# A change to a kernel

A Trainium2 kernel in raw Bass. Each change is traced through the code before it is run; then its result is given, and at the end why.

## The inputs

From the reference program:

~~~python
D_MODEL = 1024
BATCH = 1
SEQ = 128
DEPTH = 2
DEC_BATCH = 1
DEC_SEQ = 512
PAST_LEN = 128
GRID_W = 64
HEAD_DIM = 64
A_HEADS = 8
A_KV_HEADS = 2
B_HEADS = 8
NA_ROWS = 8
NA_COLS = 16
Q_BLOCK = 128
ROPE_THETA = 10000.0
D_INNER = 2 * D_MODEL
SSD_HEAD_DIM = 64
SSD_HEADS = D_INNER // SSD_HEAD_DIM
SSD_GROUPS = 4
SSD_STATE = 128
SSD_CONV = 5
SSD_CHUNK = 128
D_FF = 2816
N_MOD = 9
N_ATTN_LAYERS = (DEPTH + 1) // 2
N_SSD_LAYERS = DEPTH // 2
EPS = 1e-6
A_Q = A_HEADS * HEAD_DIM
A_KV = A_KV_HEADS * HEAD_DIM
B_W = B_HEADS * HEAD_DIM
ATTN_IN = A_Q + 2 * A_KV + 3 * B_W
ATTN_OUT = A_Q + B_W
SSD_BC = SSD_GROUPS * SSD_STATE
SSD_CONV_DIM = D_INNER + 2 * SSD_BC
SSD_IN = D_INNER + SSD_CONV_DIM + 2 * SSD_HEADS
kernel_name = "hybrid_flow_gqa_natten_ssd_macaron"
~~~

The reference program's inputs, by name, type and shape:

~~~text
x_prompt: float32 [1, 128, 1024]
x_sample: float32 [1, 512, 1024]
cache_attn_k: float32 [1, 1, 128, 2, 64]
cache_attn_v: float32 [1, 1, 128, 2, 64]
cache_na_k: float32 [1, 1, 128, 8, 64]
cache_na_v: float32 [1, 1, 128, 8, 64]
state_ssd_fwd: float32 [1, 1, 32, 64, 128]
state_ssd_bwd: float32 [1, 1, 32, 64, 128]
c: float32 [1, 1024]
c_ctx: float32 [1024]
w_mod: float32 [2, 1024, 9216]
b_mod: float32 [2, 9216]
norm_pre: float32 [2, 3, 1024]
norm_post: float32 [2, 3, 1024]
ffn_w_gate: float32 [2, 2, 1024, 2816]
ffn_w_up: float32 [2, 2, 1024, 2816]
ffn_w_down: float32 [2, 2, 2816, 1024]
attn_w_in: float32 [1, 1024, 2304]
attn_w_out: float32 [1, 1024, 1024]
attn_q_norm: float32 [1, 64]
attn_k_norm: float32 [1, 64]
na_rpb: float32 [1, 8, 15, 31]
ssd_w_in: float32 [1, 1024, 5184]
ssd_conv_w: float32 [1, 5, 3072]
ssd_conv_b: float32 [1, 3072]
ssd_dt_bias: float32 [1, 64]
ssd_a_log: float32 [1, 2, 32]
ssd_d: float32 [1, 32]
ssd_norm: float32 [1, 2048]
ssd_w_out: float32 [1, 2048, 1024]
~~~

## The kernel

This version passes the check below. Parts that the changes do not touch are left out, as marked.

~~~python
import concourse.bass as bass
from concourse import mybir
from contextlib import ExitStack
import numpy as np
F32 = mybir.dt.float32
F32R = mybir.dt.float32r
ACT = mybir.ActivationFunctionType
ALU = mybir.AluOpType
AXX = mybir.AxisListType.X
D = 1024
KD = D // 128
CTX, LAT = 128, 512
T = CTX + LAT
# ... lines 14 to 34 left out
class Phase:
    def __init__(self, name, s, N, nk, role, w, w0=0, freer="dve"):
        self.name, self.s, self.N, self.nk, self.role = name, s, N, nk, role
# ... lines 38 to 41 left out
def phases_of(s):
# ... lines 43 to 48 left out
    if s == 1:
        return [Phase("ain", s, 18, KD, "F", "ain"), Phase("aout", s, KD, KD, "L", "aout")]
# ... lines 51 to 54 left out
def units_of(phases):
    units = []
    for p in phases:
        p.u0 = len(units)
# ... lines 59 to 68 left out
        p.u1 = len(units)
    at, freed, tenant, events = 0, {"dve": 0, "act": 0}, {}, 0
    held = None
    for i, u in enumerate(units):
# ... lines 73 to 77 left out
        u.before = [tenant[b] for b in u.banks if b in tenant]
        for b in u.banks:
            tenant[b] = u
        if u.p.name in ("guA", "guB"):
            if u.n % 2 == 0:
                held = u
            else:
                freed["dve"] += 2 * len(u.hs)
                held.freed = u.freed = freed["dve"]
                held.event = u.event = events
                u.gate = held
                events += 1
        else:
            freed[u.p.freer] += len(u.hs)
            u.freed = freed[u.p.freer]
    return units
class Steps:
    def __init__(self, eng, sem):
        self.eng, self.sem, self.n = eng, sem, 0
    def __call__(self, ins):
        ins.then_inc(self.sem, 1)
        self.n += 1
    def wait(self):
        self.eng.wait_ge(self.sem, self.n)
GROUPS, GH = 4, 8
LATE = (4, 3, 2)
PREPASS = [(j, g) for g in range(GROUPS) for j in LATE]
ITEMS = [(j, g) for j in range(BLK) for g in range(GROUPS)]
STATES = [(j, g, 1) for j, g in PREPASS] + [(j, g, w) for j, g in ITEMS for w in ((0, 1) if j == 0 else (0,) if j < BLK - 1 else ())]
class Job:
    def __init__(self, i, kind, t, b):
        self.i, self.kind, self.t, self.b = i, kind, t, b
        na = kind in ("nc", "nl")
        self.tq, self.tk, self.to = (6 + t, 10 + t, 4 + t) if na else (t, 4, t)
        self.n = {"gc": CTX, "nc": CTX, "gl": T, "nl": 2 * WIN + CTX}[kind]
        self.tiles = [(h, j) for h in range(2) for j in range(self.n // 128)]
        self.groups = [self.tiles[q:q + 4] for q in range(0, len(self.tiles), 4)]
# ... lines 115 to 120 stand in the diff
        kinds += [("nc", t, 0)] + [("nl", t, b) for b in range(4)]
    jobs = [Job(i, *k) for i, k in enumerate(kinds)]
    n, tenant = 0, {}
    for job in jobs:
        job.g0 = n
        job.before = []
        for q in range(len(job.groups)):
            job.before.append(tenant.get(q))
            tenant[q] = n
            n += 1
        job.g1 = n
    return jobs
def build(nc, d, subs):
    phases = [p for s in subs for p in phases_of(s)]
    units = units_of(phases)
    by_name = {(p.name, p.s): p for p in phases}
    last_sub = subs[-1]
    def units_in(p):
        return units[p.u0:p.u1]
    h_event = {(u.p.name[2], u.p.s, u.n // 2, h): u.event
               for u in units if u.p.name in ("guA", "guB") for h in u.hs}
    mod_at, t = {}, FIRST_MODS
    for u in units:
        if not u.place[0] and u.p.name in ("guA", "guB", "dnA") and u.u > FIRST:
            mod_at[u.u] = list(range(t, min(2 * MT, t + (2 if u.p.name == "dnA" and u.p.s == 0 else 1))))
            t += len(mod_at[u.u])
    jobs = attention_jobs()
    z_units = [u for u in units if u.p.name in ("sz", "szB")]
    ctx = ExitStack()
    with ctx:
        def sb(name, shape, dt=F32):
            return ctx.enter_context(nc.sbuf_tensor(name, shape, dt))
        def sem(name):
            return ctx.enter_context(nc.semaphore(name))
        x = sb("x", [128, KD, T])
        M0 = (nc.sbuf_base + 31) // 32 * 32
        xh = sb("xh", [128, KD, T], F32R)
        xl = sb("xl", [128, KD, T], F32R)
# ... lines 159 to 186 left out
        ident, hones, rotm = cst[:, 0:128], cst[:, 128:256], cst[:, 256:384]
        pt = at("pt", [128, 18, T], 0)
# ... lines 189 to 192 left out
        vb = at("vb", [128, 512], 57856)
        vn = at("vn", [128, 8, 512], 59904)
# ... lines 195 to 234 left out
        third = (by_name["soutA", 4].u0 + 2) % SPLITS
# ... lines 236 to 254 left out
        P = ctx.enter_context(nc.psum_tensor("P", [128, 8, 512], F32))
# ... lines 256 to 272 left out
        lo_done = sem("lo_done")
        unit_done = sem("unit_done")
        freed = {"dve": sem("freed_dve"), "act": sem("freed_act")}
# ... lines 276 to 306 left out
        kv_out = sem("kv_out")
# ... lines 308 to 311 left out
        hq_norm = sem("hq_norm")
# ... lines 313 to 315 left out
        v_tr = sem("v_tr")
        v_cp = sem("v_cp")
# ... lines 318 to 320 left out
        p_done = sem("p_done")
        pn_done = sem("pn_done")
        tr_done = sem("tr_done")
        ptr_done = sem("ptr_done")
        pv_done = sem("pv_done")
        o_hi = sem("o_hi")
        o_done = sem("o_done")
# ... lines 328 to 393 left out
        def flat(s):
            return P[:, 2 * s:2 * s + 2, :].rearrange("p b c -> p (b c)")
# ... lines 396 to 410 left out
        def queries(ap, job):
            t0 = CTX + 128 * job.b if job.kind in ("gl", "nl") else 0
            return ap[:, t0:t0 + 128]
        PRE, POST = 0, 1
# ... lines 415 to 439 left out
        SIDES = (((0, 0, CTX), (1, CTX, C)), ((1, C, T),))
# ... lines 441 to 444 left out
        WHOLE = ((0, 0, CTX), (1, CTX, T))
# ... lines 446 to 449 left out
        def _(sp):
# ... lines 451 to 457 left out
            def load_unit(u):
                if u.u >= 2:
                    sp.wait_ge(lo_done, u.u - 1)
                sp.dma_start(raw[:, u.u % 2, 0:u.p.nk * 128], d[u.p.w][u.p.w0 + u.n]).then_inc(arrived[u.u % 2], 16)
            def load_first(k):
# ... lines 463 to 466 left out
                dst = mraw[:, :, :].rearrange("p a b -> p (a b)") if k == 6 else wfirst[:, k % 7, :]
                sp.dma_start(dst, d["wfirst"][k]).then_inc(first_in[k], 16)
# ... lines 469 to 477 left out
            for dst, src in ((bmod[:, :, :], d["bmod"]), (npre[:, :, :, :], d["npre"]),
                             (npost[:, :, :, :], d["npost"]), (cst[:, :], d["cst"])):
                sp.dma_start(dst, src).then_inc(in_sem, 16)
# ... lines 481 to 485 left out
            def attention_inputs(p):
                sp.wait_ge(unit_done, p.u0)
                for dst, src in ((gqk[:, :], d["gqk"]), (kc[:, :, :], d["kc"]),
                                 (vc[:, :], d["vc"]), (trig[:, :, :], d["trig"])):
                    sp.dma_start(dst, src).then_inc(attn_in, 16)
            def ssd_inputs(p):
                sp.wait_ge(unit_done, p.u0)
                sp.wait_ge(mod_mac, made(2 * MT))
                for dst, src in ((tri[:, :, :], d["tri"]), (cw[:, :, :], d["cw"]), (svec[:, :], d["svec"]), (scst[:, :], d["scst"])):
                    sp.dma_start(dst, src).then_inc(ssd_in, 16)
            def ssd_states(p):
                sp.wait_ge(unit_done, p.u0)
                sp.dma_start(sbw[:, 3, :], d["s0"][1]).then_inc(st_in, 16)
                sp.dma_start(sf[:, :], d["s0"][0]).then_inc(st_in, 16)
                sp.wait_ge(lo_done, p.u0 + 2)
# ... lines 501 to 513 left out
            for u in units:
                p = u.p
                if p.name == "aout" and u.u == p.u0 + 6:
                    sp.wait_ge(unit_done, p.u0 + 1)
                    load_conditions()
                if p.name == "soutA" and u.u == p.u0 + 2:
# ... lines 520 to 524 left out
                if p.name == "ain" and u.u == p.u0 + 8:
                    attention_inputs(p)
                if p.name == "sz" and u.u == p.u0 + 2:
# ... lines 528 to 539 left out
            sp.wait_ge(kv_out, 32)
            sp.wait_ge(out_sem, 16 * (1 + KD // 2))
        @block.gpsimd
        def _(pool):
# ... lines 544 to 551 left out
            def blocks(j, t):
                n = 2 * j + t
                if n == 0:
                    pool.wait_ge(rows_done, 2)
                    pool.wait_ge(unit_done, by_name["soutA", 4].u0)
# ... lines 557 to 618 left out
            for u in units:
# ... lines 620 to 626 left out
                if u.p.name == "sx" and u.u == u.p.u1 - 1:
                    scan()
        @block.scalar
        def _(act):
            def high(u):
# ... lines 632 to 634 left out
                n = u.p.nk * 128
                nc.scalar.copy(wh[:, u.u % SPLITS, 0:n], raw[:, u.u % 2, 0:n]).then_inc(hi_done, 1)
            def square(kind, s, h, k):
# ... lines 638 to 649 left out
                src = x if kind == PRE else ft
                nc.scalar.square(sq_slot(h, k), half(src[:, k, :], h)).then_inc(sq_done[h], 1)
# ... lines 652 to 661 left out
            def first_copy(k):
# ... lines 663 to 665 left out
                nc.scalar.copy(first_rows[:, k % 2, :], P[:, 6 + k % 2, 0:256]).then_inc(first_cp, 1)
            def first_shifted(k):
                for h in range(2):
                    act.wait_ge(t_done[h], k + 1)
                for c, t0, t1 in WHOLE:
                    nc.scalar.activation(xh[:, k, t0:t1], ft[:, k, t0:t1], ACT.Identity, bias=mod[:, k, c:c + 1]).then_inc(xh_done[c], 1)
# ... lines 672 to 682 left out
            def quad_copy(s, h):
                act.wait_ge(quad_sum[h], s)
                nc.scalar.copy(sq_slot(h, 1), norm_total(PRE, s, h)).then_inc(quad_cp[h], 1)
# ... lines 686 to 697 left out
            def shifted(s, h, k):
                act.wait_ge(t_done[h], KD * s + k + 1)
                for c, t0, t1 in SIDES[h]:
                    ins = nc.scalar.activation(xh[:, k, t0:t1], ft[:, k, t0:t1], ACT.Identity, bias=mod[:, SHIFT[s] + k, c:c + 1])
                ins.then_inc(xh_done[h], 1)
            def post_square(s, h, u, k):
                act.wait_ge(freed["dve"], u.freed)
                square(POST, s, h, k)
            def window0(s, i, last):
                if i:
                    post_square(s, 1, units[by_name[last].u0 + KD + i - 1], i - 1)
                else:
                    if s != 1:
                        nc.scalar.preload_act_table_set(LOG_EXP)
                    post_square(s, 0, units[by_name[last].u0 + KD - 1], KD - 1)
# ... lines 713 to 723 left out
            def window1(s, i, last):
                if i == 0:
                    post_square(s - 1, 1, units[by_name[last].u1 - 1], KD - 1)
# ... lines 727 to 737 left out
            def head_square(k):
                act.wait_ge(freed["dve"], units[by_name["ain", 1].u0 + AHEAD + k].freed)
                if k >= 2:
                    act.wait_ge(hq_sum, k - 1)
                nc.scalar.square(sqb[:, k % 2, :], pt[:, k, :]).then_inc(hq_sq, 1)
            def head_root(k):
                r = rsb[:, k % 2, :]
                act.wait_ge(hq_sum, k + 1)
                if k >= 2:
                    act.wait_ge(hq_norm, k - 1)
                nc.scalar.activation(two(r), P[:, 6:8, 0:C], ACT.Ln, bias=eps[:, 0:1], scale=1.0 / HD).then_inc(hq_log, 1)
                act.wait_ge(hq_log, k + 1)
                nc.scalar.activation(r, r, ACT.Exp, scale=-0.5).then_inc(hq_root, 1)
            def prepare(i):
                if i == 0:
                    head_square(0)
                if i < 5:
                    head_root(i)
                    if i < 4:
                        head_square(i + 1)
            def load_bias(t):
                act.dma_start(tb[t % 2][:, :], d["bias"][t]).then_inc(tb_in[t % 2], 16)
            def exps(job):
                i, q = job.i, job.i % 4
                if i >= 2:
                    act.wait_ge(tr_done, jobs[i - 2].g1)
                for h in range(2):
                    act.wait_ge(nm_done, maxima(job, h))
                    nc.scalar.activation(pb[:, i % 2, h, 0:job.n], score(job)[:, h, :], ACT.Exp, bias=st[:, 1, q, h:h + 1],
                                         scale=1.0 if job.kind[0] == "n" else HD ** -0.5,
                                         accum_out=st[:, 2, q, h:h + 1]).then_inc(p_done, 1)
            def shares(job):
                i, q = job.i, job.i % 4
                act.wait_ge(rc_done, i - 15)
                for h in range(2):
                    p = pb[:, i % 2, h, 0:job.n]
                    nc.scalar.activation(p, p, ACT.Copy, scale=st[:, 3, q, h:h + 1]).then_inc(pn_done, 1)
            def turn(job):
                i = job.i
                if i >= 2:
                    act.wait_ge(pv_done, i - 1)
                for q, group in enumerate(job.groups):
# ... lines 780 to 798 stand in the diff
                    if i < len(jobs):
# ... lines 800 to 807 stand in the diff
                if n == 20:
                    for i in range(4):
                        act.wait_ge(z_out[i], 16 * len(z_units[i::4]))
                act.wait_ge(conv_done, q + 3)
                nc.scalar.activation(xs[:, n, 0:CTX], cv[:, b, 0:CTX], ACT.Silu)
                nc.scalar.activation(xs[:, n, CTX:T], cv[:, b, CTX + 4:T + 4], ACT.Silu).then_inc(xs_done, 1)
            def decays(m):
                A = nc.scalar.activation
                if m == 0:
                    nc.scalar.preload_act_table_set(LOG_EXP)
                    act.wait_ge(sp_dve, 1)
                    A(ex[0:64, :], neg[0:64, :], ACT.Exp).then_inc(sp_act, 1)
                    act.wait_ge(sp_dve, 2)
                    A(sp_ln[0:64, :], up[0:64, :], ACT.Ln).then_inc(sp_act, 1)
                    act.wait_ge(ssd_in, 64)
                    A(arow, arow, ACT.Exp).then_inc(sp_act, 1)
                    nc.scalar.copy(identr, ident)
                    nc.scalar.copy(tmaskr, tmask)
                if m == 2:
                    act.wait_ge(dt_floor, 1)
                    A(lndt[:, :, :], lndt[:, :, :], ACT.Ln).then_inc(ln_done, 1)
                if m == 3:
                    act.wait_ge(dec_sum, 1)
                    A(wdt[:, :, :, :], P[:, 6, 0:320].rearrange("p (w j h) -> p w j h", w=2, j=BLK), ACT.Exp).then_inc(dec_exp, 1)
                    A(cd[:, :, :], P[:, 7, 0:320].rearrange("p (j h) -> p j h", j=BLK), ACT.Exp).then_inc(dec_exp, 1)
                if m == 4:
                    act.wait_ge(dec_sum, 2)
                    A(ec[:, :, :, :], P[:, 6, 0:320].rearrange("p (w j h) -> p w j h", w=2, j=BLK), ACT.Exp).then_inc(dec_exp, 1)
                if m in (5, 6):
                    act.wait_ge(rows_sum, m - 4)
                    if m == 6:
                        act.wait_ge(rows_done, 1)
                    nc.scalar.copy(hi_rows.bitcast(F32R), flat(3)[:, 0:T]).then_inc(rows_hi, 1)
            def scan():
                A = nc.scalar.activation
                act.wait_ge(xs_done, XT + BCT + 2)
                for g in range(GROUPS):
# ... lines 845 to 847 left out
                    nc.scalar.copy(btok[:, 0:128 * len(LATE)], P[:, 5, 0:128 * len(LATE)]).then_inc(b_cp, 1)
                def tokens_of(j):
                    act.wait_ge(b_tr, GROUPS + j + 1)
                    act.wait_ge(s_sum, sum(1 for x in STATES[len(PREPASS):] if x[0] < j) + len(PREPASS))
                    nc.scalar.copy(btok[:, :], P[:, 7, :]).then_inc(b_cp, 1)
# ... lines 853 to 866 left out
                for i in range(-1, len(ITEMS)):
                    nxt = i + 1
                    if nxt < len(ITEMS):
# ... lines 870 to 873 left out
                        nc.scalar.copy(xtok[:, nxt % 2, :], P[:, 2, :]).then_inc(x_cp, 1)
# ... lines 875 to 883 left out
                def high_y(f):
                    act.wait_ge(y_done, GROUPS * (BLK - 1) + f // 4 + 1)
                    act.wait_ge(off_done, len(ITEMS) - GROUPS)
                    nc.scalar.copy((xh if f < KD else yh)[:, f % KD, :], xs[:, f, :]).then_inc(y_high, 1)
# ... lines 888 to 912 left out
            for u in units:
# ... lines 914 to 919 left out
                if where == "L0" and i:
                    post_square(s, 0, units[p.u0 + i - 1], i - 1)
# ... lines 922 to 929 left out
                if s == 2 and p.name == "guA" and u.u == p.u0 + 2 * AHEAD:
# ... lines 931 to 938 left out
                elif p.name == "sx":
                    q, n = u.u - p.u0, u.n
# ... lines 941 to 943 left out
                    nc.scalar.copy(pad[:, b, 2:2 + CTX], acc(u)[:, 0, 0:CTX])
                    nc.scalar.copy(pad[:, b, CTX + 6:C + 6], acc(u)[:, 0, CTX:C])
                    nc.scalar.copy(pad[:, b, C + 6:T + 6], acc(u)[:, 1, :]).then_inc(pad_done, 1)
                    if q:
                        convolved(units[u.u - 1])
                    if u.u == p.u1 - 1:
                        convolved(u)
                elif p.name in ("sz", "szB"):
# ... lines 952 to 959 left out
                    nc.scalar.activation(z, acc(u), ACT.Silu).then_inc(freed["act"], len(u.hs))
                    act.wait_ge(freed["act"], u.freed)
# ... lines 962 to 965 left out
                if p.name == "sx" and u.u == p.u0:
                    decays(6)
                if p.name == "ain" and u.u == p.u1 - 1:
                    attention(p)
                if p.name == "sx" and u.u == p.u1 - 1:
# ... lines 971 to 975 left out
        def _(dve):
# ... lines 977 to 980 left out
            def low(u):
                dve.wait_ge(arrived[u.u % 2], 16 * (u.u // 2 + 1))
                dve.wait_ge(hi_done, u.u + 1)
                n = u.p.nk * 128
                V.tensor_tensor(wl[:, u.u % SPLITS, 0:n], raw[:, u.u % 2, 0:n],
                                wh[:, u.u % SPLITS, 0:n].bitcast(F32), ALU.subtract).then_inc(lo_done, 1)
# ... lines 987 to 1016 left out
            def lows(s, h, k):
                dve.wait_ge(xh_done[h], KD * s + k + 1)
                for c, t0, t1 in SIDES[h]:
                    ins = V.scalar_tensor_tensor(xl[:, k, t0:t1], ft[:, k, t0:t1], mod[:, SHIFT[s] + k, c:c + 1],
                                                 xh[:, k, t0:t1].bitcast(F32), ALU.add, ALU.subtract)
# ... lines 1022 to 1048 left out
            def mod_tile(t):
# ... lines 1050 to 1052 left out
                w, products = mraw[:, t % 2, :], nbuf[:, 0:D]
                for c in range(2):
                    if t == FIRST_MODS:
                        dve.wait_ge(silu_c, 4)
                    V.scalar_tensor_tensor(products if c == 0 else w, w, 1.0, sc[c][:, :], ALU.mult, ALU.mult,
                                           accum_out=mod[:, t, c:c + 1]).then_inc(mod_mac, 1)
            def head_norm(k):
                dve.wait_ge(attn_in, 16 * 4)
                dve.wait_ge(hq_root, k + 1)
                V.scalar_tensor_tensor(pt[:, k, :], pt[:, k, :], gqk[:, k // 4:k // 4 + 1], rsb[:, k % 2, :],
                                       ALU.mult, ALU.mult).then_inc(hq_norm, 1)
            def rope(k):
                dve.wait_ge(rot_done, k + 1)
                dve.wait_ge(hq_norm, k + 1)
                V.tensor_tensor(turned[:, :], P[:, 6, :], trig[:, 1, :], ALU.mult).then_inc(at_free, 1)
                me(V.tensor_tensor(pt[:, k, CTX:T], pt[:, k, CTX:T], trig[:, 0, :], ALU.mult))
                me.wait()
                dve.wait_ge(at_free, k + 1)
                V.tensor_tensor(pt[:, k, CTX:T], pt[:, k, CTX:T], turned[:, :], ALU.add).then_inc(roped, 1)
                dve.wait_ge(roped, k + 1)
            def prepare(i):
# ... lines 1074 to 1077 left out
                if i == 6:
                    dve.wait_ge(va_tr, 1)
                    V.tensor_copy(vt[:, :, :], flat(3)[:, 0:T].rearrange("p (b c) -> p b c", b=BLK)).then_inc(at_free, 1)
            def bias(job):
# ... lines 1082 to 1085 left out
                me(V.tensor_tensor(score(job)[:, :, 0:2 * WIN], score(job)[:, :, 0:2 * WIN], table, ALU.add))
# ... lines 1087 to 1102 left out
            def shares(job):
                i, q = job.i, job.i % 4
                dve.wait_ge(p_done, 2 * i + 2)
# ... lines 1106 to 1114 left out
            def take(job):
                i = job.i
                o = P[:, out_bank(job), 0:128]
                if job.kind == "nl":
                    o = o.rearrange("p (c r) -> p r c", r=8)
                    hi, lo = [grid(m[:, job.to, CTX:T])[:, :, 16 * job.b:16 * job.b + 16] for m in (xh, xl)]
                else:
                    hi, lo = [queries(m[:, job.to, :], job) for m in (xh, xl)]
                dve.wait_ge(pv_done, i + 1)
                V.tensor_copy(hi, o).then_inc(o_hi, 1)
                dve.wait_ge(o_hi, i + 1)
                V.tensor_tensor(lo, o, hi.bitcast(F32), ALU.subtract).then_inc(o_done, 1)
            def attention(p):
                for i in range(len(jobs) + 2):
                    if 1 <= i <= len(jobs):
                        shares(jobs[i - 1])
                    if i < len(jobs):
                        front(jobs[i])
                    if i >= 2:
                        take(jobs[i - 2])
                    if i + 1 < len(jobs) and jobs[i + 1].kind == "nl":
                        bias(jobs[i + 1])
                dve.wait_ge(kv_out, 32)
            def decays(m):
                if m == 0:
                    v, mx, e, u = dtr[0:64, :], sp_max[0:64, :], ex[0:64, :], up[0:64, :]
                    ng, ln = neg[0:64, :], sp_ln[0:64, :]
                    dve.wait_ge(freed["dve"], units[by_name["sdt", 4].u0].freed)
# ... lines 1143 to 1174 left out
                if m == 3:
                    dve.wait_ge(ln_done, 1)
                    for src, dst in ((da, cols_a), (lndt, cols_d)):
                        rows = dst.rearrange("p j (g w k h) -> p j g w k h", g=GROUPS, w=2, k=4)
                        heads = src[:, :, :].rearrange("p j (w g h) -> p j w g h", w=2, g=GROUPS)
                        for w in range(2):
                            for k in range(4):
                                if src is da or k >= 2:
                                    ins = V.tensor_scalar(rows[:, :, :, w, k, :], heads[:, :, w, :, :],
                                                          -1.0 if src is da and k >= 2 else 1.0, None, ALU.mult)
# ... lines 1185 to 1189 left out
                if m in (5, 6):
                    t = m - 5
                    rows, hi = rk_rows[:, t, :], hi_rows
                    dve.wait_ge(rows_hi, t + 1)
                    me(V.tensor_scalar(rows, flat(3)[:, 0:T], kmask[:, 0:1], None, ALU.mult))
                    me.wait()
                    me(V.scalar_tensor_tensor(rows, hi, kmask[:, 1:2], rows, ALU.mult, ALU.add))
# ... lines 1197 to 1200 left out
            def scan():
                heads = lambda ap: ap.rearrange("p (h q) -> p h q", h=GH)
                def weighted(n, src):
# ... lines 1204 to 1206 left out
                    V.tensor_tensor(heads(xw[:, n % 2, :]), heads(src), bc_last(wdt[:, w, j, GH * g:GH * g + GH], HD),
                                    ALU.mult).then_inc(xw_done, 1)
                def take(n):
# ... lines 1210 to 1219 left out
                    if w == 0:
                        src = dst = sf[:, cols]
                        bank = 7
                    else:
                        src, dst = sbw[:, j - 1, cols], sbw[:, j - 2, cols]
# ... lines 1225 to 1228 left out
                    else:
                        me(V.tensor_tensor(heads(dst), heads(src), decay, ALU.mult))
                        me.wait()
                    V.tensor_tensor(dst, dst, P[:, bank, :], ALU.add).then_inc(s_done, 1)
                dve.wait_ge(lo_done, by_name["soutA", 4].u0 + 2)
# ... lines 1234 to 1242 left out
                def products(i, hf):
                    j, g = ITEMS[i]
                    dve.wait_ge(em_add, 2 * i + hf + 1)
                    dve.wait_ge(cb_done, j + 1)
                    m = em[:, i % 2, 512 * hf:512 * hf + 512].rearrange("p (h l) -> p h l", h=4)
                    V.tensor_tensor(m, m, bc_mid(P[:, 3, 128 * g:128 * g + 128], 4), ALU.mult).then_inc(m_done, 1)
# ... lines 1249 to 1265 left out
                def low_y(f):
                    h, l = (xh, xl) if f < KD else (yh, yl)
# ... lines 1268 to 1272 left out
                for i in range(-1, len(ITEMS)):
# ... lines 1274 to 1276 left out
                    if nxt < len(ITEMS):
# ... lines 1278 to 1289 left out
                        products(nxt, 0)
# ... lines 1291 to 1296 left out
                        products(nxt, 1)
# ... lines 1298 to 1340 left out
            def first_lows(k):
                for h in range(2):
                    dve.wait_ge(xh_done[h], k + 1)
                for c, t0, t1 in WHOLE:
                    V.scalar_tensor_tensor(xl[:, k, t0:t1], ft[:, k, t0:t1], mod[:, k, c:c + 1],
                                           xh[:, k, t0:t1].bitcast(F32), ALU.add, ALU.subtract).then_inc(xn_ready[c], 1)
            def with_bias(lo, n):
                dve.wait_ge(mod_mac, made(lo + n))
                me(V.tensor_tensor(mod[:, lo:lo + n, :], mod[:, lo:lo + n, :], bmod[:, lo:lo + n, :], ALU.add))
# ... lines 1350 to 1371 left out
            for u in units:
# ... lines 1373 to 1389 left out
                if p.name == "sx" and u.u == p.u0:
# ... lines 1391 to 1397 left out
                if p.name in ("guA", "guB"):
                    if n % 2:
# ... lines 1400 to 1403 left out
                        t, hi, lo = tokens(ht[:, :], u), tokens(hh[:, m, :], u), tokens(hl[:, m, :], u)
                        V.tensor_tensor(t, acc(u), tokens(sg[:, e % 2, :], u), ALU.mult).then_inc(freed["dve"], 2 * len(u.hs))
                        dve.wait_ge(freed["dve"], u.freed)
                        V.tensor_copy(hi, t).then_inc(hh_done, 1)
                        dve.wait_ge(hh_done, e + 1)
                        V.tensor_tensor(lo, t, hi.bitcast(F32), ALU.subtract).then_inc(h_ready, 1)
                elif p.name == "ain":
                    if n < 6:
                        ins = V.tensor_copy(tokens(pt[:, n, :], u), acc(u))
                    else:
                        factor = HD ** -0.5 if n < 10 else 1.0
                        turned_grid = grid_columns(pt[:, n, CTX:T])
                        if u.hs[0] == 0:
                            V.tensor_scalar(pt[:, n, 0:CTX], P[:, u.banks[0], 0:CTX], factor, None, ALU.mult)
                            ins = V.tensor_scalar(turned_grid[:, 0:3, :], grid(P[:, u.banks[0], CTX:C]), factor, None, ALU.mult)
                        if u.hs[-1] == 1:
                            ins = V.tensor_scalar(turned_grid[:, 3:8, :], grid(P[:, u.banks[-1], 0:C]), factor, None, ALU.mult)
                    ins.then_inc(freed["dve"], len(u.hs))
                elif p.name in ("dnA", "aout", "soutA"):
                    V.tensor_copy(tokens(ft[:, n, :], u), acc(u)).then_inc(freed["dve"], len(u.hs))
                elif p.name in ("dnB", "soutB"):
                    V.tensor_tensor(tokens(ft[:, n, :], u), tokens(ft[:, n, :], u), acc(u), ALU.add).then_inc(freed["dve"], len(u.hs))
                elif p.name == "sx":
                    q = u.u - p.u0
# ... lines 1428 to 1430 left out
                    for k in range(5):
                        src = pad[:, b, k:k + T + 4]
                        if k == 0:
                            V.tensor_scalar(cv[:, b, :], src, w[:, 0:1], w[:, 5:6], ALU.mult, ALU.add).then_inc(freed["dve"], 2)
                            dve.wait_ge(freed["dve"], u.freed)
                        else:
                            ins = V.scalar_tensor_tensor(cv[:, b, :], src, w[:, k:k + 1], cv[:, b, :], ALU.mult, ALU.add)
# ... lines 1438 to 1443 left out
                    if u.u == p.u1 - 1:
# ... lines 1445 to 1447 left out
                elif p.name == "sdt":
                    V.tensor_scalar(two(dtr[:, :]), acc(u), dtb, None, ALU.add).then_inc(freed["dve"], 2)
# ... lines 1450 to 1455 left out
                if p.name == "ain" and u.u == p.u1 - 1:
# ... lines 1457 to 1460 left out
        def _(pe):
# ... lines 1462 to 1464 left out
            def total(kind, s, h, k):
                first = k == DIRECT[kind][0]
                before = norm_before(kind, s, h)
                if first and before:
                    pe.wait_ge(lg_done[before[2]], norm_no(before[0], before[1]) + 1)
# ... lines 1470 to 1479 left out
            def quad(s, h, g):
                before = norm_before(PRE, s, h)
                if g == 0:
                    pe.wait_ge(lg_done[before[2]], norm_no(before[0], before[1]) + 1)
# ... lines 1484 to 1502 left out
                    total(POST, s - 1, 1, KD - 1)
                if place in PRE_QUAD[1]:
                    quad(s, 1, PRE_QUAD[1][place])
                if place == PRE_TOTAL[1]:
                    quad_total(s, 1)
            def first_units(us):
                def first_products(u, k):
                    if k == 0:
                        pe.wait_ge(lo_done, u.u + 1)
                    ins = products(u, k, xh, xl)
                    if k == KD - 1:
                        ins.then_inc(unit_done, 1)
                for k in range(KD):
                    for h in range(2):
                        pe.wait_ge(xn_ready[h], k + 1)
                    first_products(us[0], k)
                    if k + 2 < KD:
                        first_turn(k + 2)
                    first_products(us[1], k)
                    if k + 3 < KD:
                        first_sums(k + 3)
                    if k:
                        first_products(us[-1], k - 1)
                first_products(us[-1], KD - 1)
            def products(u, k, rh, rl):
                for w, m in ((wh, rh), (wh, rl), (wl, rh)):
                    for i, h in enumerate(u.hs):
                        ins = nc.tensor.matmul(P[:, u.banks[i], 0:C], w[:, u.u % SPLITS, k * 128:(k + 1) * 128],
                                               m[:, k, C * h:C * h + C],
                                               start=(k == 0 and w is wh and m is rh),
                                               stop=(k == u.p.nk - 1 and w is wl))
                return ins
            def unit(u):
                p, s = u.p, u.p.s
                rh, rl = {"dnA": (hh, hl), "dnB": (hh, hl), "soutB": (yh, yl)}.get(p.name, (xh, xl))
# ... lines 1538 to 1544 stand in the diff
                        for h in u.hs:
                            pe.wait_ge(h_ready, h_event[p.name[2], s, k, h] + 1)
                    if p.name == "aout" and u.n == 0:
                        pe.wait_ge(o_done, 1 + max(job.i for job in jobs if job.to == k))
                    if p.name == "soutA" and u.n == 0:
                        pe.wait_ge(y_split, k + 1)
                    if p.name == "soutB" and u.n == 0:
                        pe.wait_ge(y_split, KD + k + 1)
                    for tenth in range(10):
                        if min(p.nk - 1, tenth * p.nk // 10) == k:
                            if p.name == "ain" and not u.place[0]:
                                prepare(u.n - AHEAD, tenth, s)
                            if p.name == "szB":
                                decays((u.n, tenth), s)
                            if p.name == "sx" and u.u == p.u0:
                                decays((6, tenth), s)
                            if p.name == "soutA" and (u.n, tenth) == (2, 0):
                                gated_totals()
                            if u.place[0] == "L1":
                                window0(s, (u.place[1], tenth))
                            if u.place[0] == "F0" and s:
                                window1(s, (u.place[1], tenth))
                    ins = products(u, k, rh, rl)
                ins.then_inc(unit_done, 1)
# ... lines 1569 to 1575 stand in the diff
                    pe.wait_ge(p_done, max(2 * (i - 1), 32))
                halves = [slice(64 * h, 64 * h + 64) for h in range(2)]
                if job.kind in ("gc", "nc"):
                    for h, rows in enumerate(halves):
                        ins = nc.tensor.matmul(score(job)[:, h, :], queries(pt[rows, job.tq, :], job), pt[rows, job.tk, 0:CTX], start=True, stop=True)
                else:
                    n = LAT if job.kind == "gl" else 2 * WIN
                    for h, rows in enumerate(halves):
                        keys = pt[rows, job.tk, CTX:T]
                        if job.kind == "nl":
                            keys = keys[:, 8 * WINDOW[job.b]:8 * WINDOW[job.b] + 2 * WIN]
                        nc.tensor.matmul(score(job)[:, h, 0:n], queries(pt[rows, job.tq, :], job), keys, start=True, stop=True)
                    for h, rows in enumerate(halves):
                        ins = nc.tensor.matmul(score(job)[:, h, n:n + CTX], queries(pt[rows, job.tq, :], job),
                                               kc[rows, 0 if job.kind == "gl" else 1 + job.t, :], start=True, stop=True)
                ins.then_inc(qk_done, 1)
            def turn(job):
# ... lines 1593 to 1599 stand in the diff
                    for c, (h, j) in enumerate(group):
                        ins = nc.tensor.transpose(P[:, 4 + q, 128 * c:128 * c + 128], pb[:, i % 2, h, 128 * j:128 * j + 128], ident)
                    ins.then_inc(tr_done, 1)
# ... lines 1603 to 1608 stand in the diff
                for j in range(m):
                    for h in range(2):
                        cols = slice(64 * h, 64 * h + 64)
                        cache = slice(64 * h, 64 * h + 64) if job.kind == "gl" else slice(128 * (1 + job.t) + 64 * h, 128 * (1 + job.t) + 64 * h + 64)
                        own = slice(128 * job.t + 64 * h, 128 * job.t + 64 * h + 64)
                        if job.kind == "gc":
                            v = vt[:, 0, cols]
                        elif job.kind == "nc":
                            v = vb[:, own]
                        elif j == m - 1:
                            v = vc[:, cache]
                        else:
                            v = vt[:, 1 + j, cols] if job.kind == "gl" else vn[:, 2 * job.b + j, own]
                        c = 128 * (m * h + j)
# ... lines 1623 to 1652 stand in the diff
                    nc.tensor.matmul(P[:, 6, :], rotm, pt[:, i - 1, CTX:T], start=True, stop=True).then_inc(rot_done, 1)
                if tenth == 5 and i < 5:
                    if i:
                        pe.wait_ge(at_free, i)
                    else:
                        pe.wait_ge(xn_ready[1], KD * (s + 1))
                    pe.wait_ge(hq_sq, i + 1)
                    for b in range(2):
                        ins = nc.tensor.matmul(P[:, 6 + b, 0:C], hones, sqb[:, i % 2, b * C:(b + 1) * C], start=True, stop=True)
                    ins.then_inc(hq_sum, 1)
                if tenth == 0 and i == 6:
                    pe.wait_ge(at_free, 5)
                    for b in range(BLK):
                        ins = nc.tensor.transpose(flat(3)[:, 128 * b:128 * b + 128], pt[:, 5, 128 * b:128 * b + 128], ident)
                    ins.then_inc(va_tr, 1)
            mm = nc.tensor.matmul
            def decays(place, s):
                if place == (2, 0):
                    pe.wait_ge(sp_dve, 3)
                    pe.wait_ge(xn_ready[1], KD * (s + 1))
                    for j in range(BLK):
                        ins = nc.tensor.transpose(P[:, 7, 64 * j:64 * j + 64], dtr[0:64, chunk(j)], ident[0:64, 0:64])
                    ins.then_inc(dt_tr, 1)
                if place == (3, 0):
                    pe.wait_ge(da_done, 1)
                    for w in range(2):
                        mm(P[:, 6, 160 * w:160 * w + 160].rearrange("p (j h) -> p j h", j=BLK), tri[:, 2 + w, :],
                           da[:, :, 32 * w:32 * w + 32], start=True, stop=True)
                    mm(P[:, 7, 0:320], ones[:, :], da[:, :, :].rearrange("p j h -> p (j h)"), start=True, stop=True).then_inc(dec_sum, 1)
                if place == (4, 0):
                    pe.wait_ge(dec_exp, 2)
                    for w in range(2):
                        ins = mm(P[:, 6, 160 * w:160 * w + 160].rearrange("p (j h) -> p j h", j=BLK), tri[:, w, :],
                                 da[:, :, 32 * w:32 * w + 32], start=True, stop=True)
                    ins.then_inc(dec_sum, 1)
                if place in ((5, 0), (6, 5)):
# ... lines 1689 to 1694 left out
                    for j in range(BLK):
                        for r in range(4):
                            c = 128 * t + 32 * r
                            rows = flat(3)[32 * r:32 * r + 32, chunk(j)]
                            mm(rows, cols_d[:, j, c:c + 32], ident, start=True, stop=False)
                            ins = mm(rows, cols_a[:, j, c:c + 32], tri[:, r % 2, :], start=False, stop=True)
                    ins.then_inc(rows_sum, 1)
            def scan(last):
                pe.wait_ge(freed["dve"], last.freed)
                pe.wait_ge(rows_done, 2)
                def turn_x(j, g, bank):
                    for q in range(4):
                        ins = nc.tensor.transpose(P[:, bank, 128 * q:128 * q + 128], xs[:, 4 * g + q, chunk(j)], ident)
                    ins.then_inc(x_tr, 1)
                def turn_b(j, bank):
                    for g in range(GROUPS):
                        ins = nc.tensor.transpose(P[:, bank, 128 * g:128 * g + 128], xs[:, XT + g, chunk(j)], ident)
# ... lines 1712 to 1717 left out
                def turn_late(g):
                    for c, j in enumerate(LATE):
                        ins = nc.tensor.transpose(P[:, 5, 128 * c:128 * c + 128], xs[:, XT + g, chunk(j)], ident)
# ... lines 1721 to 1737 left out
                def products(j):
                    if j:
                        pe.wait_ge(m_done, 2 * GROUPS * j)
                    for g in range(GROUPS):
                        ins = mm(P[:, 3, 128 * g:128 * g + 128], xs[:, XT + g, chunk(j)], xs[:, XT + 4 + g, chunk(j)], start=True, stop=True)
                    ins.then_inc(cb_done, 1)
# ... lines 1744 to 1763 left out
                for i in range(-1, len(ITEMS)):
                    nxt = i + 1
                    if nxt < len(ITEMS):
# ... lines 1767 to 1773 left out
                        if nxt == 0:
                            products(0)
# ... lines 1776 to 1795 left out
                    if i >= 0:
# ... lines 1797 to 1799 left out
                        if nxt < len(ITEMS) and ITEMS[nxt][1] == 0:
                            products(ITEMS[nxt][0])
# ... lines 1802 to 1807 left out
                        for q in range(4):
# ... lines 1809 to 1811 left out
                            if j:
                                for out, h in pair:
                                    ins = mm(out, toff[:, i % 2, 64 * h:64 * h + 64], ident, start=False, stop=True)
# ... lines 1815 to 1856 left out
            for u in units:
                if u.u >= FIRST:
                    unit(u)
                if u.p.name == "ain" and u.u == u.p.u1 - 1:
                    attention(u.p)
                if u.p.name == "sx" and u.u == u.p.u1 - 1:
# ... lines 1863 to 1879 left out
def neighbourhood_tables(rpb):
    r, c = np.arange(8), np.arange(16)
    out = np.full((HEADS, 16, 8, 3, 32, 8), NEG, np.float32)
    for w, (q0, k0) in enumerate(((0, 0), (16, 8), (48, 32))):
        first = np.clip(q0 + c - 8, 0, 48)
        for i in range(16):
            for j in range(32):
                if first[i] <= k0 + j < first[i] + 16:
                    dc = k0 + j - q0 - i + 15
                    out[:, i, :, w, j, :] = rpb[:, r[None, :] - r[:, None] + 7, dc]
    return out.reshape(4, 2, 128, 3, 256).transpose(0, 2, 1, 3, 4).reshape(4, 128, 6 * 256)
def kernel(**inp):
# ... lines 1892 to 1900 left out
    I = {k: np.asarray(v) for k, v in inp.items()}
# ... lines 1902 to 1928 left out
    put("aout", units(np.concatenate([pair(a_out[:512]), a_out[512:]])))
# ... lines 1930 to 1952 left out
    kind = i // 8 % 4
# ... lines 1954 to 1957 left out
    d["kv"] = nc.dram_tensor("kv_d", (128, 10, CTX), F32, kind="ExternalOutput").ap()
# ... lines 1959 to 1962 left out
    kv = r["kv_d"].transpose(1, 0, 2).reshape(10 * 128, CTX).T
    cut = lambda a, h: a.reshape(1, 1, CTX, h, HD)
    out = (y[None, :CTX], y[None, CTX:], cut(kv[:, 0:128], 2), cut(kv[:, 128:256], 2), cut(kv[:, 256:768], 8),
           cut(kv[:, 768:1280], 8))
    return out + tuple(r["s_ctx_d"][w].T.reshape(1, 1, 32, HD, 128) for w in range(2))
SUBS = (0, 1, 2, 3, 4, 5)
~~~

## The check

Each version is built for the chip and then run in the instruction-level simulator with its race detector on. The run must end, and the outputs must be finite and agree with the reference within bounds. A version can fail by a data race, a semaphore race, a deadlock, NaN or inf, wrong values, a read of memory that it has not written, or a refusal by the build. The simulator fills memory that was never written with NaN and refuses most reads of bytes that still belong to an earlier tile.

## Change 1, to the kernel above

~~~diff
--- before.py
+++ after.py
@@ -115,6 +115,7 @@
 WIN = 128
 WINDOW = (0, 8, 24, 32)
 GLOBALS = 16
+RIDERS = [(f, b) for f in (2, 3) for b in range(4)] + [("vb", 0), ("vb", 2)]
 def attention_jobs():
     kinds = [("gl", t, b) for t in range(4) for b in range(4)] + [("gc", t, 0) for t in range(4)]
     for t in range(4):
@@ -780,19 +781,13 @@
                     act.wait_ge(tr_done, job.g0 + q + 1)
                     n = 128 * len(group)
                     nc.scalar.copy(ptr[i % 2][:, 512 * q:512 * q + n], P[:, 4 + q, 0:n]).then_inc(ptr_done, 1)
+            def rider(i):
+                f, b = RIDERS[i - 1]
+                act.wait_ge(v_tr, 2 + i)
+                dst = vb[:, 128 * b:128 * b + 256] if f == "vb" else vn[:, 2 * b:2 * b + 2, 128 * f:128 * f + 128]
+                src = P[:, 6, 256:512] if f == "vb" else P[:, 6, 256:512].rearrange("p (b c) -> p b c", b=2)
+                nc.scalar.copy(dst, src).then_inc(v_cp, 1)
             def attention(p):
-                act.wait_ge(hq_norm, 5)
-                act.wait_ge(freed["dve"], units[p.u1 - 1].freed)
-                act.dma_start(d["kv"][:, 0:2, :], pt[:, 4:6, 0:CTX]).then_inc(kv_out, 16)
-                act.dma_start(d["kv"][:, 2:10, :], pt[:, 10:18, 0:CTX]).then_inc(kv_out, 16)
-                load_bias(0)
-                for f in range(4):
-                    act.wait_ge(v_tr, f + 1)
-                    nc.scalar.copy(vn[:, :, 128 * f:128 * f + 128], flat(f).rearrange("p (b c) -> p b c", b=8)).then_inc(v_cp, 1)
-                act.wait_ge(v_tr, 5)
-                nc.scalar.copy(vb[:, :], P[:, 4, :]).then_inc(v_cp, 1)
-                act.wait_ge(kv_out, 32)
-                load_bias(1)
                 for i in range(len(jobs) + 1):
                     if i and jobs[i - 1].kind != "gl":
                         shares(jobs[i - 1])
@@ -800,8 +795,24 @@
                         exps(jobs[i])
                         if jobs[i].kind == "nl" and jobs[i].b == 3 and jobs[i].t < 2:
                             load_bias(jobs[i].t + 2)
+                    if i == 0:
+                        for f in range(2):
+                            act.wait_ge(v_tr, f + 1)
+                            nc.scalar.copy(vn[:, :, 128 * f:128 * f + 128], flat(2 + f).rearrange("p (b c) -> p b c", b=8)).then_inc(v_cp, 1)
+                        act.wait_ge(hq_norm, 5)
+                        act.wait_ge(freed["dve"], units[p.u1 - 1].freed)
                     if i:
                         turn(jobs[i - 1])
+                    if 1 <= i <= 2:
+                        lo, hi, k = ((0, 2, 4), (2, 10, 10))[i - 1]
+                        act.dma_start(d["kv"][:, lo:hi, :], pt[:, k:k + hi - lo, 0:CTX]).then_inc(kv_out, 16)
+                    if i == 3:
+                        load_bias(0)
+                    if i == 8:
+                        act.wait_ge(kv_out, 32)
+                        load_bias(1)
+                    if 2 <= i <= len(RIDERS) + 1:
+                        rider(i - 1)
             def convolved(u):
                 q, n = u.u - u.p.u0, u.n
                 b = q % 2
@@ -1538,7 +1549,7 @@
                 for v in u.before:
                     pe.wait_ge(freed[v.p.freer], v.freed)
                 pe.wait_ge(lo_done, u.u + 1)
-                for k in range(p.nk):
+                for k in range(4 if p.name == "aout" and u.u == p.u0 else 0, p.nk):
                     if p.role == "F" and u.n == 0:
                         pe.wait_ge(xn_ready[u.hs[0]], KD * s + k + 1)
                     if p.name in ("dnA", "dnB") and u.n == 0:
@@ -1569,7 +1580,6 @@
             def scores_of(job):
                 i = job.i
                 if job.kind == "gl":
-                    pe.wait_ge(v_cp, 2)
                     if i:
                         pe.wait_ge(p_done, 2 * i)
                 else:
@@ -1593,7 +1603,7 @@
                 i = job.i
                 for q, group in enumerate(job.groups):
                     if job.before[q] is None:
-                        pe.wait_ge(v_cp, 5)
+                        pe.wait_ge(v_cp, 1 if q < 2 else 2)
                     else:
                         pe.wait_ge(ptr_done, job.before[q] + 1)
                     pe.wait_ge(pn_done, 2 * i + group[-1][0] + 1)
@@ -1603,6 +1613,8 @@
             def weigh(job):
                 i = job.i
                 pe.wait_ge(ptr_done, job.g1)
+                if job.kind == "nc":
+                    pe.wait_ge(v_cp, 2 + len(RIDERS))
                 if i >= 1:
                     pe.wait_ge(o_done, i if job.kind == "gl" else i - 1)
                 m = job.n // 128
@@ -1623,30 +1635,53 @@
                         ins = nc.tensor.matmul(P[64 * h:64 * h + 64, out_bank(job), 0:128], v, ptr[i % 2][:, c:c + 128],
                                                start=(j == 0), stop=(j == m - 1))
                 ins.then_inc(pv_done, 1)
+            def rider(i):
+                f, b = RIDERS[i - 1]
+                pe.wait_ge(ptr_done, jobs[i].before[2] + 1)
+                pe.wait_ge(v_cp, 1 + i)
+                for r in range(2):
+                    out = P[:, 6, 256 + 128 * r:384 + 128 * r]
+                    if f == "vb":
+                        ins = nc.tensor.transpose(out, pt[:, 14 + b + r, 0:CTX], ident)
+                    else:
+                        k0 = CTX + 8 * WINDOW[b] + WIN * r
+                        ins = nc.tensor.transpose(out, pt[:, 14 + f, k0:k0 + WIN], ident)
+                ins.then_inc(v_tr, 1)
             def attention(p):
                 pe.wait_ge(freed["dve"], units[p.u1 - 1].freed)
                 pe.wait_ge(at_free, 6)
-                for f in range(4):
-                    for b in range(4):
-                        for r in range(2):
-                            k0 = CTX + 8 * WINDOW[b] + WIN * r
-                            c = 128 * (2 * b + r)
-                            ins = nc.tensor.transpose(flat(f)[:, c:c + 128], pt[:, 14 + f, k0:k0 + WIN], ident)
-                    ins.then_inc(v_tr, 1)
-                pe.wait_ge(v_cp, 3)
-                for f in range(4):
-                    ins = nc.tensor.transpose(P[:, 4, 128 * f:128 * f + 128], pt[:, 14 + f, 0:CTX], ident)
-                ins.then_inc(v_tr, 1)
                 pe.wait_ge(roped, 5)
                 for i in range(len(jobs) + 2):
                     if i < len(jobs) and (jobs[i].kind == "gl" or jobs[i - 1].kind == "gl"):
                         scores_of(jobs[i])
+                    if i == 0:
+                        for f in range(2):
+                            for b in range(4):
+                                for r in range(2):
+                                    k0 = CTX + 8 * WINDOW[b] + WIN * r
+                                    c = 128 * (2 * b + r)
+                                    ins = nc.tensor.transpose(flat(2 + f)[:, c:c + 128], pt[:, 14 + f, k0:k0 + WIN], ident)
+                            ins.then_inc(v_tr, 1)
                     if i + 1 < len(jobs) and jobs[i].kind != "gl":
                         scores_of(jobs[i + 1])
                     if i >= 2:
                         weigh(jobs[i - 2])
+                    if 2 <= i <= len(RIDERS) + 1:
+                        rider(i - 1)
                     if 1 <= i <= len(jobs):
                         turn(jobs[i - 1])
+                    if i == len(jobs) - 1:
+                        u = units[p.u1]
+                        pe.wait_ge(p_done, 2 * len(jobs) - 2)
+                        pe.wait_ge(lo_done, u.u + 1)
+                        for k in range(2):
+                            begun(u, k)
+                    if i == len(jobs):
+                        for k in range(2, 4):
+                            begun(u, k)
+            def begun(u, k):
+                pe.wait_ge(o_done, 1 + max(job.i for job in jobs if job.to == k))
+                products(u, k, xh, xl)
             def prepare(i, tenth, s):
                 if tenth == 0 and 1 <= i <= 5:
                     pe.wait_ge(hq_norm, i)
~~~

### Trace

1. The hunks in order.
 - `RIDERS`: ten entries, (2,0..3), (3,0..3), ("vb",0), ("vb",2).
 - ACT: the V copies before the loop go. `flat(2+f)` copies for f = 0, 1 enter trip 0. The two kv DMAs go to trips 1 and 2, `load_bias(0)` to trip 3, `load_bias(1)` to trip 8, and riders run on trips 2 to 11 (bank 6, columns 256:512, `v_tr`, `v_cp`).
 - `unit`: the first `aout` unit starts at k = 4.
 - `scores_of`: the `v_cp` wait of "gl" jobs goes.
 - `turn`: first use of a bank waits for `v_cp` 1 or 2.
 - `weigh`: "nc" waits for `v_cp` 12.
 - PE: riders, and `begun` on trips 39 and 40 with the banks of `units[p.u1]`.

2. Job list. "gl" is i = 0..15, with n = 640, ten tiles and groups of 4, 4, 2. "gc" is 16..19. Then four rounds of one "nc" and four "nl" fill 20..39. For "gl", `turn` writes banks 4 and 5 whole and bank 6 columns 0:256. Groups number 3i, 3i+1, 3i+2.

3. Do the trip-0 transposes strike the scores? `flat(2)` is banks 4 and 5, `flat(3)` banks 6 and 7. One half's 640 score columns need two banks, so two halves fill four banks; the definition of `score` is left out, and banks 0-3 fit the `4 + q` of `turn`. Earlier tenants of 4-7 are closed by `pe.wait_ge(freed["dve"], units[p.u1 - 1].freed)` and `pe.wait_ge(at_free, 6)`, five ropes plus the `vt` copy. Job 0's turn waits `v_cp` 1 for banks 4 and 5, and 2 for bank 6. `weigh(jobs[0])` comes later on PE. This closes.

4. ACT no longer waits `hq_norm` 5 before writing `vn`. `exps(jobs[0])` precedes the copies and waits `nm_done`, which needs the scores, which follow `pe.wait_ge(roped, 5)`. The kv DMAs still follow `hq_norm` 5 and `freed`. Closed by that chain.

5. Counts. PE gives `v_tr` 2 on trip 0, and rider i gives 2+i; ACT rider i waits `v_tr, 2 + i`. ACT gives `v_cp` 2, then 2+i; PE rider i waits `v_cp, 1 + i`. Rider 1: 3 and 2. Rider 5: 7 and 6. Rider 10: 12 and 11. "nc" waits 12, the total. Every wait is met by an increment from an earlier trip of the other queue, so these waits form no cycle.

6. Operands. Rider 1 reads `pt[:, 16, 128:256]` and then `[256:384]` into two 128-column blocks; ACT views 256 columns as two blocks for `vn[:, 0:2, 256:384]`. Rider 9 turns rows 14 and 15 of the context into `vb[:, 0:256]`, rider 10 rows 16 and 17 into `vb[:, 256:512]`. Shapes agree, and all of `vn` and `vb` is written before job 20 weighs. The "gl" and "gc" jobs read `vt` and `vc` only.

7. Bank 6, first and middle riders. PE trip 2 does `weigh(0)`, `rider(1)`, `turn(1)`. `rider(1)` waits `ptr_done` 3, so ACT has finished reading job 0's bank 6. ACT trip 2 does `turn(1)` and then its rider copy. On PE trip 3 `rider(2)` waits `v_cp` 3 before `turn(2)` writes bank 6. Thus each rider copy is closed by the next rider's wait. Rider 6 waits `v_cp` 7 in the same way.

8. Bank 6, last rider. PE trip 11 runs `rider(10)` and `turn(jobs[10])`. ACT trip 11 runs `exps(jobs[11])`, the copies of `turn(jobs[10])`, then the rider copy reading `P[:, 6, 256:512]`. PE trip 12 has no rider. It runs `scores_of(jobs[12])` (waits `p_done` 24, from the exps issued ahead of the rider copy), `weigh(jobs[10])` (`ptr_done` 33, the copy just before the rider copy, and an `o_done`), then `turn(jobs[11])`. For q = 2 that waits `ptr_done` 33 and `pn_done` 24. `pn_done` follows `p_done` 24, again earlier than the rider copy. Does any wait require `v_cp` 12? The first is in `weigh` of job 20.

9. So PE writing bank 6 columns 0:256 and ACT reading columns 256:512 are unordered. Bytes are disjoint, but the Trainium skill's PSUM page says two engines in one bank and quadrant collide even at disjoint columns, and that guarding must be by bank. In time, PE has scores, a weigh and eight transposes first, so actual overlap is unlikely; an order-based detector would still see it.

10. Does `load_bias(1)` on trip 8 land on live bytes? `tb` placement is left out. Before, it followed both `v_tr` 5 and `kv_out` 32, so every V row of `pt` was consumed by then. Now ACT has passed rider 6 on trip 7. Riders 7 and 8 still read row 17, rider 9 rows 14 and 15, rider 10 rows 16 and 17. The kept wait `act.wait_ge(kv_out, 32)` suggests that `tb[1]` shares bytes with rows sent out: 4, 5 and 10 to 17. Rows 4 and 10 to 13 are keys still needed, and a 6144-byte table does not fit in row 5's 2560 bytes, which would leave rows 14 to 17. If so, the DMA overwrites V rows unread by PE. This is an inference, not a printed line.

11. `begun`. Trip 39 waits `p_done` 78, so jobs 0..38 are out of their score banks; job 39's scores stay live, and whether they avoid `u.banks` is left out. For k = 0..3 the `o_done` thresholds are 17..20, long met. `start` fires at k = 0, `unit` resumes at k = 4, and the `unit_done` count is unchanged. `lo_done` for this unit must come before ACT leaves its attention; the look-ahead lines are left out, though passing code splits weights ahead into `SPLITS` slots. Nothing printed contradicts it.

12. Removed `v_cp, 2` in `scores_of`: it guarded `flat(0)` and `flat(1)`, which no longer receive V. It closes with that move.

13. Forecast. Ranked first are two accesses that no printed wait orders: rider 10's copy against job 11's third group in bank 6, certain in the wait graph but on disjoint columns, and the bias DMA on trip 8 against riders 7 to 10, dependent on a hidden address. Both would show as a data race. Counts, shapes and the remaining waits close. Should it pass, the riskiest access is the bank 6 copy of rider 10, kept apart only by time.

Verdict before the run: it fails with a data race (chance of passing: 37 in 100).

### Result

The version failed with a data race.

~~~text
RaceCondition: Single-core race (core 0)
READ(pt_56) without proper synchronization with prior op WRITE(tb_68) that updates tb_in1 to 16, but this READ only waited on tb_in1 >= 0. The prior op is SDMA packets on HWDGE queue of Activation (qActDynamicHW) engines 0,1,2,3,4,5,6,7,8,9,10,11,12,13,14,15 (#3 on engine 0).
Prior Instruction I-2547 : ACT DMACopy wait:S[kv_out]>=32 out=[dt.float32@tb_68_set:[[1536, 128], [1, 1536]]] in=[dt.float32@bias_d_set+196608:[[1536, 128], [1, 1536]]] queue=qActDynamicHW mode=Copy oob_is_err=True cce_op=AluOpType.bypass single_packet=False ant_dge_precooked=True  update:S[tb_in1]+=16
Current Instruction I-16322 :  PE Matmult wait:S[v_cp]>=10 out=[dt.float32@P_set+3328:[[4096, 128], [1, 128]]] in=[dt.float32@cst_set:[[384, 128], [1, 128]], dt.float32@pt_56_set+8960:[[11520, 128], [1, 128]]] start_tensor_calc=True stop_tensor_calc=True is_transpose=True tile_size=(128, 128) tile_position=(0, 0) 
~~~

## Trying a fix

Step 10: I-2547 is `load_bias(1)` on ACT trip 8; I-16322 is rider 9's first transpose (`v_cp` 10, offset 8960 = 14 * 640, row 14). The load must follow `v_tr` 12, passed on trip 11. Step 9's copy is likewise unguarded; PE needs `v_cp` 12 before `turn(jobs[11])`.

~~~diff
--- before.py
+++ after.py
@@ -809,5 +809,5 @@
                     if i == 3:
                         load_bias(0)
-                    if i == 8:
+                    if i == len(RIDERS) + 2:
                         act.wait_ge(kv_out, 32)
                         load_bias(1)
@@ -1669,4 +1669,6 @@
                     if 2 <= i <= len(RIDERS) + 1:
                         rider(i - 1)
+                    if i == len(RIDERS) + 2:
+                        pe.wait_ge(v_cp, 2 + len(RIDERS))
                     if 1 <= i <= len(jobs):
                         turn(jobs[i - 1])
~~~

On ACT trip 12 the wait for `v_tr` 12 lies behind, so all rider reads precede the table DMA, still long before job 26 needs it. PE's wait for `v_cp` 12 is met by ACT trip 11, whose inputs PE issued earlier, so no cycle forms. DMA order and counts stay. The remaining risk is a later hidden fault, chiefly `begun` on trips 39 and 40 with its unprinted banks and weight slots. Chance of passing: 77 in 100.

The patched version passed the check.

The run confirms the two hunks together: the order and counts close in the check; the patched version was not run on a chip. Moving the load cures the reported race and gives up its early overlap with riders 7 to 10. The bank 6 wait was not tested alone and is not proven by the run; it holds back all of `turn(jobs[11])`, though only its third group, `q == 2`, writes bank 6.

## Why change 1 failed

The deciding rule is in the message: a DMA's write and another engine's read of overlapping bytes need an ordering wait. `kv_out` 32 covers only the DMAs that read `pt`, not PE's reads. In the starting kernel `act.wait_ge(v_tr, 5)` came before the load and covered every V transpose.

A chip would be harmed: the table can land on V before rider 9 turns it, leaving bias values in `vb`. Not run on a chip.

The trace in hindsight. Step 10 decided it. The address of `tb[1]` was inferred there by elimination; the message settles that it overlaps row 14.

Step 5 is false in "an earlier trip of the other queue": ACT's rider i waits for `v_tr` from PE's rider i, which runs on the same trip number, i + 1. Its conclusion of no cycle still holds, because PE's riders wait only for ACT copies of earlier trips. Step 13 is too wide in "the bias DMA on trip 8 against riders 7 to 10". A 1536-element table that meets columns 0:128 of row 14 ends before element 10624, and row 17 starts at 10880, so riders 7 and 8 are untouched. Rider 9 is proved; rider 10 is likely.

The second fault, in steps 8 and 9, recounts correctly, but no message reports it. The patched version lacks it: its second hunk makes PE wait for `v_cp` 12 before `turn(jobs[11])`, so ACT's last rider copy has left bank 6. Step 11 rested on left-out lines; the patched version passed with `begun` unchanged.

To carry over. When reads of a buffer are spread into later loop trips, check each DMA that reuses its bytes: a wait for the DMAs that read the buffer does not cover another engine's later reads.
